# Two stacks of mixer layers with attention, retrieved experts and feed-forward

A Trainium2 kernel in raw Bass, and a series of changes to it. Each change is traced through the code, then its result is given.

The kernel runs two layers of a first mixer with attention, gates and a product-key expert lookup, then two layers of a second mixer with attention, Fourier, pooling, convolution and feed-forward parts. Weights stream by DMA through a ring of four blocks of 16 tiles, paced by `block_full` and `block_free`. The tensor engine fills four PSUM banks in the item order of `ITEMS` and adds one to `bank_full` per item; the scalar or vector engine empties item m and adds one to `bank_free[m % 4]`. For the experts, Pool gathers picked rows into eight slots, the vector engine forms dot products and diagonal weights, the scalar engine applies Gelu, and the tensor engine accumulates into `y_acc`. Explicit semaphores order every hand-over, and the phases share one `arena`.

## The inputs

The reference program's inputs, by name, type and shape:

~~~text
x: float32 [1, 256, 1024]
norm_mix: float32 [2, 1024]
w_in: float32 [2, 1024, 4352]
gate_bias: float32 [2, 2, 1024]
qk_norm: float32 [2, 4, 64]
na_rpb: float32 [2, 8, 15, 31]
swa_sink: float32 [2, 8]
w_branch_na: float32 [2, 512, 1024]
w_branch_swa: float32 [2, 512, 1024]
w_out: float32 [2, 1024, 1024]
norm_ffn: float32 [2, 1024]
peer_query: float32 [2, 1024, 2048]
peer_sub_keys: float32 [2, 2, 128, 128]
peer_down: float32 [2, 16384, 1024]
peer_up: float32 [2, 16384, 1024]
c_2: float32 [1, 1024]
ctx_2: float32 [1, 256, 1024]
c_ctx_2: float32 [1024]
w_mod_2: float32 [2, 1024, 6144]
b_mod_2: float32 [2, 6144]
g_norm1_2: float32 [2, 1024]
g_norm2_2: float32 [2, 1024]
w_in_2: float32 [2, 1024, 1536]
q_norm_g_2: float32 [2, 64]
k_norm_g_2: float32 [2, 64]
w_fourier_2: float32 [2, 256, 256]
conv_dw_w_2: float32 [2, 31, 256]
conv_dw_b_2: float32 [2, 256]
conv_ln_g_2: float32 [2, 256]
conv_ln_b_2: float32 [2, 256]
w_conv_pw_2: float32 [2, 256, 256]
w_pool_2: float32 [2, 4, 64, 64]
pool_scale_2: float32 [2, 256]
w_out_2: float32 [2, 1024, 1024]
w_ffn_in_2: float32 [2, 1024, 5632]
w_ffn_out_2: float32 [2, 2816, 1024]
~~~

## The kernel

This version passes the check below. Parts that the changes do not touch are left out, as marked.

~~~python
import math
from contextlib import ExitStack
import numpy as np
import concourse.bass as bass
from concourse import mybir
FP32 = mybir.dt.float32
U32 = mybir.dt.uint32
ALU = mybir.AluOpType
ACT = mybir.ActivationFunctionType
AX = mybir.AxisListType
P = 128
D = 1024
KD = D // P
T = 256
TT = T // P
DEPTH = 2
EPS = 1e-6
HD = 64
NA_HEADS = 8
GQA_HEADS = 8
GRID_W = 64
GRID_H = T // GRID_W
WIN_ROWS, WIN_COLS = 8, 16
SWA_WINDOW = 128
THETA = 10000.0
KEYS = 128
TOPK = 16
PEER_HEADS = 8
HALVES = 2 * PEER_HEADS
CONV = 31
CONV_PAD = CONV // 2
POOL_WINDOWS = (2, 4, 8, 16)
D_FF = 2816
KF = D_FF // P
N_MOD = 6 * KD
SCALE = HD ** -0.5
MASKED = -1e30
BT = 16
RING = 4
N_QK1, N_V1, N_GATE = 13, 5, 2 * KD
N_FM2, N_TM2 = 9, 3
WIDE = 4
TM_WIDE = WIDE
MOD_PAD = P // WIDE
MOD_ROUNDS = N_MOD // (WIDE * WIDE)
MOD_STEPS = MOD_ROUNDS * KD
MOD_NORM, MOD_HEADS, MOD_MERGE, MOD_FFN = 4, 4, 4, 4
MOD_UNITS = range(0, N_GATE, 2)
GQA_ORDER = [h for pair in zip(range(4), range(4, 8)) for h in pair]
ATT2_ORDER = [0, 2, 1, 3]
def columns(parts):
    at, out = 0, {}
    for name, n in parts:
        out[name] = (at, n)
        at += n
    return out, at
# ... lines 57 to 62 left out
C2, C2_N = columns([
    ("ones_c", P), ("rot2", P), ("cos2", 2 * T), ("sin2", 2 * T), ("dft_d", 2 * P), ("dft_n", 2 * TT * T),
    ("pool", len(POOL_WINDOWS) * TT * T)]
    + [(f"{n}{l}", w) for l in range(DEPTH) for n, w in (
        ("g1", KD), ("g2", KD), ("g_q", 1), ("g_k", 1), ("dw_w", 2 * CONV), ("dw_b", 2),
        ("ln_g", 2), ("ln_b", 2), ("pool_scale", 2))])
TILES_MIX1 = N_MOD * KD + (N_QK1 + N_V1 + N_GATE) * KD + 2 * KD * 4 + KD * KD + HALVES * KD
TILES_L2 = (N_FM2 + TM_WIDE) * KD + 4 + 4 + 2 + KD * KD + 2 * KF * KD + KD * KF
def blocks(tiles):
    return -(-tiles // BT)
BLOCKS_L1 = blocks(TILES_MIX1)
N_BLOCKS = -(-DEPTH * (BLOCKS_L1 + blocks(TILES_L2)) // RING) * RING
SLOTS = PEER_HEADS * TOPK
PICKS = TT * SLOTS
HEADS = TT * PEER_HEADS
ROWS = 8
GROUP = 2
GROUPS = PICKS // GROUP
TILE_GROUPS = SLOTS // GROUP
Y_AT = 4
def item_table():
    at, table = 0, {}
    def add(name, n=1):
        nonlocal at
        table.setdefault(name, []).extend(range(at, at + n))
        at += n
    def attention(name, units, beside=None):
        for u in range(min(2, units)):
            add(name + "S")
        for u in range(units):
            add(name + "T")
            if u + 2 < units:
                add(name + "S")
            if beside:
                add(beside)
            add(name + "O")
    for l in range(DEPTH):
        for name, n in (("norm", 1), ("qk", 7), ("headnorm", 7), ("val", 3), ("rot", 3)):
            add(f"{name}{l}", n)
        attention(f"att{l}", N_GATE, f"gate{l}")
        add(f"branch{l}", 8)
        for name, n in (("out", 4), ("fnorm", 1), ("query", 8), ("score", 8), ("ytr", 2 * TT)):
            add(f"{name}{l}", n)
    for l in range(DEPTH):
        for name, n in (("norm2_", 1), ("fm", 9),
                        ("tm", 2 * TT), ("hn2_", 3), ("rot2_", 2)):
            add(f"{name}{l}", n)
        if l == 0:
            attention(f"attc{l}", 4)
        attention(f"attx{l}", 8)
        streams = 2 if l == 0 else 1
        for name, n in (("dft", 3 * streams), ("four", 2), ("pool", 2 * streams), ("plin", 2),
                        ("mean", 1), ("var", 1), ("pw", 2), ("out2_", 8), ("fnorm2_", 1),
                        ("ffn", 2 * KF), ("ffo", 8)):
            add(f"{name}{l}", n)
    return table
ITEMS = item_table()
# ... lines 120 to 128 left out
def program(nc, stream, consts1, consts2, x_in, ctx_in, na_bias, experts, out):
    ctx = ExitStack()
    with ctx:
        def sb(name, shape, dt=FP32):
            return ctx.enter_context(nc.sbuf_tensor(name, shape, dt))
# ... lines 134 to 143 left out
        work = [ctx.enter_context(nc.psum_tensor(f"work{b}", [P, 512], FP32)) for b in range(4)]
# ... lines 145 to 147 left out
        acc = ctx.enter_context(nc.psum_tensor("acc", [P, 2 * D], FP32))
# ... lines 149 to 151 left out
        def carve(*shape):
            n = math.prod(shape)
            view = arena[:, used[0]:used[0] + n]
            used[0] += n
            assert used[0] <= KEYS * T, used[0]
            if len(shape) == 2:
                return view.rearrange("p (a b) -> p a b", b=shape[1])
            if len(shape) == 3:
                return view.rearrange("p (a b c) -> p a b c", b=shape[1], c=shape[2])
            return view
# ... lines 162 to 167 left out
        gates = carve(N_GATE, T)
        bias1 = carve(NA_HEADS, 2 * T)
        prob = carve(3, 2 * T)
        prob_t = carve(2, 2 * T)
        o1 = carve(8, T)
        merged = carve(KD, T)
        mtmp = carve(2, 2 * T)
        rnorm = carve(2 * T)
        used[0] = 0
        rows = carve(ROWS, 2 * D)
        qp = carve(HALVES, T)
        sc = carve(TT, HALVES, KEYS)
        sc_rest = carve(KEYS)
        sv = carve(2, TOPK)
        si_f = carve(2, TOPK)
        si = carve(2, TOPK).bitcast(U32)
        cand = carve(TOPK, TOPK)
        cand_rest = carve(TOPK * TOPK)
        top = carve(TOPK)
# ... lines 187 to 191 left out
        expert_f = carve(TOPK)
        expert = carve(PICKS).bitcast(U32)
        expd = carve(PICKS)
        ssum = carve(HEADS)
        gate = carve(PICKS)
        dot = carve(PICKS)
        gel = carve(PICKS)
# ... lines 199 to 229 left out
        mix_lo = mixed.rearrange("p (k t) -> p k t", t=2 * T)
        mix_hi = h1[:, :, :].rearrange("p k t -> p (k t)").rearrange("p (k t) -> p k t", t=2 * T)
        csq = small[:, 0:4 * T].rearrange("p (a b) -> p a b", b=2 * T)
        ab = small[:, 0:4 * T].rearrange("p (a b) -> p a b", b=2 * T)
# ... lines 234 to 236 left out
        def k1(name, l=""):
            at, n = C1[f"{name}{l}"]
            return c1[:, at:at + n]
        def k2(name, l=""):
            at, n = C2[f"{name}{l}"]
            return c2[:, at:at + n]
        sems = {}
        def sem(name):
            if name not in sems:
                sems[name] = ctx.enter_context(nc.semaphore(name))
            return sems[name]
        block_full = [sem(f"block_full{s}") for s in range(RING)]
        block_free = [sem(f"block_free{s}") for s in range(RING)]
        rows_full = [sem(f"rows_full{s}") for s in range(ROWS)]
        rows_free = [sem(f"rows_free{s}") for s in range(ROWS)]
        bank_full = sem("bank_full")
        bank_free = [sem(f"bank_free{b}") for b in range(4)]
        def copied(eng, name, j):
            m = ITEMS[name][j]
            eng.wait_ge(bank_free[m % 4], m // 4 + 1)
        class Steps:
            def __init__(self, eng, name):
                self.eng, self.own, self.n = eng, f"{name}_step", {}
            def step(self, ins, name=None, last=True):
                name = name or self.own
                self.n[name] = self.n.get(name, 0) + 1
                ins.then_inc(sem(name), 1)
                if last:
                    self.eng.wait_ge(sem(name), self.n[name])
            def need(self, name, n):
                self.eng.wait_ge(sem(name), n)
            def full(self, name, j=0):
                m = ITEMS[name][j]
                self.eng.wait_ge(bank_full, m + 1)
                return work[m % 4]
            def free(self, ins, name, j=0):
                m = ITEMS[name][j]
                ins.then_inc(bank_free[m % 4], 1)
                self.eng.wait_ge(bank_free[m % 4], m // 4 + 1)
        block = ctx.enter_context(nc.Block())
# ... lines 277 to 307 left out
        def mix2(n):
            return mix_lo[:, n, :] if n < 4 else mix_hi[:, n - 4, :]
        @block.sync
        def _(sp):
            sp.dma_start(x1[:, :, :], x_in.rearrange("k p t -> p k t")).then_inc(sem("x_loaded"), 16)
            for s in range(RING):
                sp.dma_start(ring[:, s, :, :].rearrange("p a b -> p (a b)"), stream[s, :, :])\
                  .then_inc(block_full[s], 16)
            with sp.Fori(1, N_BLOCKS // RING) as i:
                for s in range(RING):
                    sp.wait_ge(block_free[s], i)
                    sp.dma_start(ring[:, s, :, :].rearrange("p a b -> p (a b)"),
                                 stream[bass.ds(i * RING + s, 1), :, :].rearrange("a p n -> p (a n)"))\
                      .then_inc(block_full[s], 16)
            copied(sp, f"ffo{DEPTH - 1}", KD - 1)
            sp.dma_start(out.rearrange("k p t -> p k t"), x2[:, :, T:2 * T]).then_inc(sem("stored"), 16)
            sp.wait_ge(sem("stored"), 16)
        @block.gpsimd
        def _(pool):
            pool.memset(sc_t[:, :, :], 0.0).then_inc(sem("sc_zero"), 1)
            pool.dma_start(c1[:, :], consts1[:, :]).then_inc(sem("c1_loaded"), 16)
            for l in range(DEPTH):
                if l:
                    copied(pool, f"ytr{l - 1}", 2 * TT - 1)
                pool.dma_start(bias1[:, :, :].rearrange("p a b -> p (a b)"), na_bias[l, :, :])\
                    .then_inc(sem("bias_loaded"), 16)
                for n in range(PICKS):
                    if n % TOPK == 0:
                        pool.wait_ge(sem(f"picked{l}"), n // TOPK + 1)
                    m = l * PICKS + n
                    if m >= ROWS:
                        pool.wait_ge(rows_free[m % ROWS], m // ROWS)
                    pool.indirect_dma_start(rows[:, m % ROWS, :], None, experts[l],
                                            bass.IndirectOffsetOnAxis(ap=expert[:, n:n + 1], axis=0))\
                        .then_inc(rows_full[m % ROWS], 16)
            copied(pool, f"ytr{DEPTH - 1}", 2 * TT - 1)
            pool.dma_start(c2[:, :], consts2[:, :]).then_inc(sem("c2_loaded"), 16)
            pool.dma_start(x2[:, :, 0:T], ctx_in.rearrange("k p t -> p k t")).then_inc(sem("ctx_loaded"), 16)
            pool.memset(glu[:, :, :, :], 0.0).then_inc(sem("glu_zero"), 1)
        @block.tensor
        def _(pe):
            at = [0]
            owed = []
            def mm(o, w, r, start=True, stop=True, inc=None, **kw):
                ins = nc.tensor.matmul(o, w, r, start=start, stop=stop, **kw)
                if inc is not None:
                    ins.then_inc(inc, 1)
                elif owed:
                    ins.then_inc(owed.pop(0), 1)
                return ins
            def tile():
                b, j = divmod(at[0], BT)
                if j == 0:
                    pe.wait_ge(block_full[b % RING], 16 * (b // RING + 1))
                at[0] += 1
                return ring[:, b % RING, j, :]
            def read(n=1):
                for end in range(at[0] - n + 1, at[0] + 1):
                    if end % BT == 0:
                        owed.append(block_free[(end // BT - 1) % RING])
            def tiles(n):
                b, j = divmod(at[0], BT)
                assert j + n <= BT
                if j == 0:
                    pe.wait_ge(block_full[b % RING], 16 * (b // RING + 1))
                at[0] += n
                return ring[:, b % RING, j:j + n, :].rearrange("p a b -> p (a b)")
            def align():
                n = -at[0] % BT
                at[0] += n
                read(n)
            def bank(name, j=0):
                m = ITEMS[name][j]
                if m >= 4:
                    pe.wait_ge(bank_free[m % 4], m // 4)
                return work[m % 4]
            def group(o, n_k, rhs, last, first=None):
                for k in range(n_k):
                    w = tile()
                    if first:
                        pe.wait_ge(sem(first[0]), first[1] * (k + 1))
                    read_inc = last and k == n_k - 1
                    mm(o, w, rhs(k), k == 0, k == n_k - 1, inc=bank_full if read_inc else None)
                    read()
# ... lines 392 to 402 left out
            def square_sum(name, ready, ones, src, n_k, cols):
                b = bank(name)
                pe.wait_ge(sem(ready), 1)
                for k in range(n_k):
                    mm(b[:, 0:cols], ones, src(k), k == 0, k == n_k - 1,
                       inc=bank_full if k == n_k - 1 else None)
            def transpose_to(o, src, ident, inc=None):
                ins = nc.tensor.transpose(o, src, ident)
                if inc is not None:
                    ins.then_inc(inc, 1)
            def attention(name, units, prob_, prob_t_, ready, beside=None, more=None):
                pe.wait_ge(sem(ready[0]), ready[1])
                copied(pe, *ready[2:])
                for kind, u in attention_order(len(units)):
                    if kind == "G":
                        if beside:
                            group(bank(beside, u)[:, 0:T], KD, lambda k: h1[:, k, :], True)
                            if u in MOD_UNITS:
                                more(1)
                        continue
                    un = units[u]
                    b = bank(f"{name}{kind}", u)
                    nq, nk = len(un["q"]), un["nk"]
                    if kind == "S":
                        for g in range(nq):
                            mm(b[:, g * nk:(g + 1) * nk], un["q"][g], un["k"],
                               inc=bank_full if g == nq - 1 else None)
                    elif kind == "T":
                        pe.wait_ge(sem(f"{name}_prob"), u + 1)
                        for g in range(nq):
                            for kt in range(nk // P):
                                transpose_to(b[:, (kt * nq + g) * P:(kt * nq + g + 1) * P],
                                             prob_[:, u % 3, g * nk + kt * P:g * nk + (kt + 1) * P],
                                             k1("ident"),
                                             bank_full if (g == nq - 1 and kt == nk // P - 1) else None)
                    else:
                        copied(pe, f"{name}T", u)
                        base = un["base"]
                        for kt in range(nk // P):
                            mm(b[base:base + HD, 0:nq * P], un["v"][kt],
                               prob_t_[:, u % 2, kt * nq * P:(kt + 1) * nq * P],
                               kt == 0, kt == nk // P - 1, inc=bank_full if kt == nk // P - 1 else None)
            pe.wait_ge(sem("c1_loaded"), 16)
            for l in range(DEPTH):
# ... lines 447 to 459 left out
                def mod_turn(r):
                    pe.wait_ge(sem(f"mod_row{l}"), r + 1)
                    if r:
                        pe.wait_ge(sem(f"mod_set{l}"), r)
                    for i in range(WIDE):
                        o = (MOD_ROUNDS * WIDE + i) * P
                        transpose_to(acc[:, o:o + P], mod_row[:, r % 2, i * P:(i + 1) * P], k1("ident"),
                                     sem(f"mod_turned{l}") if i == WIDE - 1 else None)
# ... lines 468 to 523 left out
                def add_up(t):
                    for a in range(2):
                        b = bank(f"ytr{l}", 2 * t + a)
                        pe.wait_ge(sem(f"y_row{l}"), 2 * t + a + 1)
                        for i in range(4):
                            transpose_to(b[:, i * P:(i + 1) * P], y_row[:, (4 * a + i) * P:(4 * a + i + 1) * P],
                                         k1("ident"), bank_full if i == 3 else None)
                for t in range(TT):
                    if t:
                        pe.wait_ge(sem(f"dotted{l}"), t * TILE_GROUPS)
                    else:
                        pe.wait_ge(sem(f"mod_set{l}"), MOD_ROUNDS)
                    for k in range(KD):
                        transpose_to(tok[:, k * P:(k + 1) * P], h1[:, k, t * P:(t + 1) * P], k1("ident"),
                                     sem(f"tok{l}") if k == KD - 1 else None)
                    if t:
                        pe.wait_ge(sem(f"y_row{l}"), 2 * t)
                    for j in range(SLOTS):
                        if t and j == Y_AT:
                            add_up(t - 1)
                        n = t * SLOTS + j
                        s = (l * PICKS + n) % ROWS
                        pe.wait_ge(sem(f"weighed{l}"), n + 1)
                        for a in range(2):
                            mm(y_acc[:, a * 512:(a + 1) * 512], diag[:, s, :], rows[:, s, D + a * 512:D + (a + 1) * 512],
                               j == 0, j == SLOTS - 1, inc=rows_free[s] if a else None)
                add_up(TT - 1)
            pe.wait_ge(sem("c2_loaded"), 16)
            for l in range(DEPTH):
                lo = 0 if l == 0 else T
                n_c = 2 * T - lo
                square_sum(f"norm2_{l}", f"sq2_{l}", k1("ones_d"), lambda k: h2[:, k, :], KD, 2 * T)
                for n in range(N_FM2):
                    c = 0 if n == 2 else lo
                    b = bank(f"fm{l}", n)
                    group(b[:, c:2 * T], KD, lambda k: h2[:, k, c:2 * T], True,
                          (f"h2_{l}", 2) if n == 0 else None)
                ws = [tiles(TM_WIDE) for _ in range(KD)]
                for t in range(2 * TT):
                    n = (N_TM2 if t >= lo // P else 1) * P
                    b = bank(f"tm{l}", t)
                    for k in range(KD):
                        mm(b[:, 0:n], h2[:, k, t * P:(t + 1) * P], ws[k][:, 0:n], k == 0, k == KD - 1,
                           inc=bank_full if k == KD - 1 else None)
                read(KD * TM_WIDE)
# ... lines 569 to 654 left out
            for s in range(RING):
                pe.wait_ge(block_full[s], at_end)
        def flat(ap):
            return ap.rearrange("p a b -> p (a b)")
        @block.scalar
        def _(act):
            A = Steps(act, "act")
            f = nc.scalar.activation
            def attention(name, units, prob_, prob_t_, beside=None):
                def exps(u):
                    un = units[u]
                    nq, nk, s = len(un["q"]), un["nk"], u % 3
                    A.need(f"{name}_score", u + 1)
                    if un["sink"] is not None:
                        for g in range(nq):
                            A.step(f(sink_e[:, s, g:g + 1], un["sink"], ACT.Exp, bias=neg_mx[:, s, g:g + 1]))
                    for g in range(nq):
                        c = prob_[:, s, g * nk:(g + 1) * nk]
                        A.step(f(c, c, ACT.Exp, bias=neg_mx[:, s, g:g + 1], accum_out=total[:, s, g:g + 1]),
                               f"{name}_exp")
                exps(0)
                for u, un in enumerate(units):
                    if u + 1 < len(units):
                        exps(u + 1)
                    base, nq = un["base"], len(un["q"])
                    b = A.full(f"{name}T", u)
                    A.free(f(prob_t_[:, u % 2, :], b[:, :], ACT.Copy), f"{name}T", u)
                    if beside:
                        b = A.full(beside, u)
                        A.free(f(gates[:, u, :], b[:, 0:T], ACT.Copy), beside, u)
                    b = A.full(f"{name}O", u)
                    A.free(f(un["o"], b[base:base + HD, 0:nq * P], ACT.Copy), f"{name}O", u)
            A.need("c1_loaded", 16)
            A.need("sc_zero", 1)
            A.step(f(sc_t[:, :, 0:2], k1("cond").rearrange("p (k s) -> p k s", s=2), ACT.Silu), "cond_silu")
            A.need("x_loaded", 16)
            for l in range(DEPTH):
                def mod_copy(r):
                    A.need(f"mod_full{l}", r + 1)
                    if r >= 2:
                        A.need(f"mod_turned{l}", r - 1)
                    A.step(f(mod_row[:, r % 2, :], acc[:, r * 512:(r + 1) * 512], ACT.Copy), f"mod_row{l}")
                if l:
                    copied(act, f"ytr{l - 1}", 2 * TT - 1)
                A.step(f(flat(h1[:, :, :]), flat(x1[:, :, :]), ACT.Square), f"sq_mix{l}")
                b = A.full(f"norm{l}")
                A.free(f(rnorm[:, 0:T], b[:, 0:T], ACT.Sqrt, bias=k1("eps")), f"norm{l}")
                for j in range(7):
                    w = 2 * T if j < 6 else T
                    b = A.full(f"qk{l}", j)
                    raw = flat(raw1[:, 2 * j:2 * j + 2, :])[:, 0:w]
                    A.free(f(raw, b[:, 0:w], ACT.Copy), f"qk{l}", j)
                    A.step(f(sq1[:, j, 0:w], raw, ACT.Square), f"sq_head{l}")
                for j in range(7):
                    w = 2 * T if j < 6 else T
                    b = A.full(f"headnorm{l}", j)
                    A.free(f(rs1[:, j, 0:w], b[:, 0:w], ACT.Sqrt, bias=k1("eps")), f"headnorm{l}", j)
                for t in range(TT):
                    b = A.full(f"val{l}", t)
                    A.free(f(v1[:, t, 0:WIDE * P], b[:, :], ACT.Copy), f"val{l}", t)
                b = A.full(f"val{l}", TT)
                A.free(f(v1[:, :, WIDE * P:], b[:, 0:T].rearrange("p (a b) -> p a b", b=P), ACT.Copy), f"val{l}", TT)
                mod_copy(0)
                attention(f"att{l}", units1(l), prob, prob_t, f"gate{l}")
                mod_copy(1)
                for j in range(KD // 2):
                    for n in (2 * j, 2 * j + 1, KD + 2 * j, KD + 2 * j + 1):
                        A.step(f(gates[:, n, :], gates[:, n, :], ACT.Sigmoid,
                                 bias=k1("gate_bias", l)[:, n:n + 1]), f"gated{l}")
                copied(act, f"out{l}", 3)
                A.step(f(flat(h1[:, :, :]), flat(x1[:, :, :]), ACT.Square), f"sq_ffn{l}")
                mod_copy(2)
                b = A.full(f"fnorm{l}")
                A.free(f(rnorm_f, b[:, 0:T], ACT.Sqrt, bias=k1("eps")), f"fnorm{l}")
                for j in range(8):
                    b = A.full(f"query{l}", j)
                    A.free(f(flat(qp[:, 2 * j:2 * j + 2, :]), b[:, :], ACT.Copy), f"query{l}", j)
                for j in range(8):
                    t, quad = divmod(j, 4)
                    b = A.full(f"score{l}", j)
                    A.free(f(flat(sc[:, t, 4 * quad:4 * quad + 4, :]), b[:, :], ACT.Copy), f"score{l}", j)
                def gates_of(h):
                    c = slice(h * TOPK, (h + 1) * TOPK)
                    A.need(f"logit{l}", h + 1)
                    A.step(f(expd[:, c], expd[:, c], ACT.Exp, accum_out=ssum[:, h:h + 1]), f"expd{l}")
                gates_of(0)
                gates_of(1)
                for q in range(GROUPS):
                    A.need(f"dotted{l}", q + 1)
                    c = slice(q * GROUP, (q + 1) * GROUP)
                    A.step(f(gel[:, c], dot[:, c], ACT.Gelu), f"gelu{l}")
                    h, at_end = divmod((q + 1) * GROUP, TOPK)
                    if at_end == 0 and h + 1 < HEADS:
                        gates_of(h + 1)
                    if (q + 1) % TILE_GROUPS == 0:
                        m = l * PICKS + (q + 1) * GROUP - 1
                        act.wait_ge(rows_free[m % ROWS], m // ROWS + 1)
                        for a in range(2):
                            o = slice(a * 512, (a + 1) * 512)
                            A.step(f(y_row[:, o], y_acc[:, o], ACT.Copy), f"y_row{l}")
            A.need("c2_loaded", 16)
            A.need("ctx_loaded", 16)
            A.need("x_copied", 1)
            for l in range(DEPTH):
                lo = 0 if l == 0 else T
                mod = mods[:, l, :, :]
                cols = [slice(s * T, (s + 1) * T) for s in range(2)]
                if l:
                    copied(act, f"ffo{l - 1}", KD - 1)
                A.step(f(flat(h2[:, :, :]), flat(x2[:, :, :]), ACT.Square), f"sq2_{l}")
                b = A.full(f"norm2_{l}")
                A.free(f(rnorm2, b[:, :], ACT.Sqrt, bias=k1("eps")), f"norm2_{l}")
                def shift(scaled, done, chunk, s0):
                    for k in range(KD):
                        for s in range(s0, 2):
                            A.need(scaled, k * (2 - s0) + s - s0 + 1)
                            c = h2[:, k, cols[s]]
                            A.step(f(c, c, ACT.Identity, bias=mod[:, chunk * KD + k, s:s + 1]), done, last=False)
                shift(f"hs2_{l}", f"h2_{l}", 0, 0)
                for n in range(N_FM2):
                    c = slice(0 if n == 2 else lo, 2 * T)
                    b = A.full(f"fm{l}", n)
                    if n < 3:
                        A.free(f(raw2[:, n, c], b[:, c], ACT.Copy), f"fm{l}", n)
                        A.step(f(sq2[:, n, c], raw2[:, n, c], ACT.Square), f"sq_head2_{l}")
                    elif n < 5:
                        A.free(f(f2[:, n - 3, c], b[:, c], ACT.Copy), f"fm{l}", n)
                    elif n < 7:
                        A.free(f(ca[:, n - 5, c], b[:, c], ACT.Copy), f"fm{l}", n)
# ... lines 784 to 810 left out
                for s in range(lo // T, 2):
                    for g in range(2):
                        j = 2 * (s - lo // T) + g
                        b = A.full(f"pool{l}", j)
                        f(zp[0:HD, g, cols[s]], b[0:HD, 0:T], ACT.Copy)
                        A.free(f(zp[HD:P, g, cols[s]], b[HD:P, T:2 * T], ACT.Copy), f"pool{l}", j)
                for g in range(2):
                    b = A.full(f"plin{l}", g)
                    A.free(f(mix2(6 + g)[:, c], b[:, c], ACT.Identity, scale=k2("pool_scale", l)[:, g:g + 1]),
                           f"plin{l}", g)
                copied(act, f"mean{l}", 0)
                for g in range(2):
                    A.step(f(csq[:, g, c], cv[:, g, c], ACT.Square), f"csq{l}")
                b = A.full(f"var{l}")
                A.free(f(rnorm2[:, c], b[:, c], ACT.Sqrt, bias=k1("eps")), f"var{l}")
                for g in range(2):
                    A.need(f"conv_normed{l}", g + 1)
                    A.step(f(cs[:, g, c], cv[:, g, c], ACT.Silu, scale=k2("ln_g", l)[:, g:g + 1],
                             bias=k2("ln_b", l)[:, g:g + 1]), f"cs{l}")
                for g in range(2):
                    b = A.full(f"pw{l}", g)
                    A.free(f(mix2(4 + g)[:, c], b[:, c], ACT.Copy), f"pw{l}", g)
                copied(act, f"out2_{l}", KD - 1)
                A.step(f(h2[:, :, c], x2[:, :, c], ACT.Square), f"sqf2_{l}")
                b = A.full(f"fnorm2_{l}")
                A.free(f(rnorm2[:, c], b[:, 0:2 * T - lo], ACT.Sqrt, bias=k1("eps")), f"fnorm2_{l}")
                shift(f"hsf2_{l}", f"hf2_{l}", 3, lo // T)
                for j in range(KF):
                    b = A.full(f"ffn{l}", 2 * j)
                    if j >= 2:
                        copied(act, f"ffn{l}", 2 * (j - 2) + 1)
                    A.free(f(silu_a[:, j % 2, c], b[:, c], ACT.Silu), f"ffn{l}", 2 * j)
        @block.vector
        def _(dve):
            V = Steps(dve, "dve")
            v = nc.vector
            def stt(o, a, s, b, op0=ALU.mult, op1=ALU.mult):
                return v.scalar_tensor_tensor(o, a, s, b, op0, op1)
            def attention(name, units, prob_):
                def score(u):
                    un = units[u]
                    nq, s = len(un["q"]), u % 3
                    b = V.full(f"{name}S", u)
                    if un["bias"] is not None:
                        V.free(stt(prob_[:, s, :], b[:, :], SCALE, un["bias"], ALU.mult, ALU.add), f"{name}S", u)
                    else:
                        V.free(v.tensor_scalar(prob_[:, s, :], b[:, :], SCALE, None, ALU.mult), f"{name}S", u)
                    V.step(v.tensor_reduce(mx[:, s, 0:nq], prob_[:, s, :].rearrange("p (a b) -> p a b", a=nq),
                                           AX.X, ALU.max))
                    if un["sink"] is not None:
                        V.step(v.tensor_scalar(neg_mx[:, s, 0:nq], mx[:, s, 0:nq], un["sink"], -1.0,
                                               ALU.max, ALU.mult), f"{name}_score")
                    else:
                        V.step(v.tensor_scalar(neg_mx[:, s, 0:nq], mx[:, s, 0:nq], -1.0, None, ALU.mult),
                               f"{name}_score")
                def normalise(u):
                    un = units[u]
                    nq, nk, s = len(un["q"]), un["nk"], u % 3
                    V.need(f"{name}_exp", sum(len(units[x]["q"]) for x in range(u + 1)))
                    if un["sink"] is not None:
                        V.step(v.tensor_tensor(total[:, s, 0:nq], total[:, s, 0:nq], sink_e[:, s, 0:nq], ALU.add))
                    V.step(v.reciprocal(total[:, s, 0:nq], total[:, s, 0:nq]))
                    for g in range(nq):
                        c = prob_[:, s, g * nk:(g + 1) * nk]
                        ins = v.tensor_scalar(c, c, total[:, s, g:g + 1], None, ALU.mult)
                        if g == nq - 1:
                            V.step(ins, f"{name}_prob")
                score(0)
                for u in range(len(units)):
                    if u + 1 < len(units):
                        score(u + 1)
                    normalise(u)
            V.need("c1_loaded", 16)
            for l in range(DEPTH):
                def normalise_features(item, r, g, done):
                    copied(dve, item, 0)
                    V.step(v.reciprocal(r, r))
                    for k in range(KD):
                        V.step(stt(h1[:, k, :], x1[:, k, :], g[:, k:k + 1], r), done, last=False)
# ... lines 890 to 928 left out
                def add_to_residual(item):
                    for j in range(4):
                        b = V.full(item, j)
                        c = flat(x1[:, 2 * j:2 * j + 2, :])
                        V.free(v.tensor_tensor(c, b[:, :], c, ALU.add), item, j)
                mod_set(1)
                add_to_residual(f"out{l}")
                normalise_features(f"fnorm{l}", rnorm_f, k1("g_ffn", l), f"h_ffn{l}")
                mod_set(2)
                def top16(values, rest, src, indices):
                    V.step(v.max(values[:, 0:8], src))
                    V.step(v.max_index(indices[:, 0:8], values[:, 0:8], src))
                    V.step(v.match_replace(rest, values[:, 0:8], src, -3.0e38))
                    V.step(v.max(values[:, 8:16], rest))
                    V.step(v.max_index(indices[:, 8:16], values[:, 8:16], rest))
                def rank(n):
                    t, h = divmod(n, PEER_HEADS)
                    c = slice(n * TOPK, (n + 1) * TOPK)
                    copied(dve, f"score{l}", 4 * t + h // 2)
                    for half in range(2):
                        top16(sv[:, half, :], sc_rest, sc[:, t, 2 * h + half, :], si[:, half, :])
                        yield
                    V.step(v.tensor_copy(si_f[:, :, :], si[:, :, :]))
                    V.step(v.tensor_tensor(cand[:, :, :], sv[:, 0, :].unsqueeze(2).broadcast_to([P, TOPK, TOPK]),
                                           sv[:, 1, :].unsqueeze(1).broadcast_to([P, TOPK, TOPK]), ALU.add))
                    yield
                    top16(top, cand_rest, flat(cand[:, :, :]), sel)
                    yield
                    V.step(v.tensor_single_scalar(place_i[:, 0, :], sel, 4, ALU.logical_shift_right), last=False)
                    V.step(v.tensor_single_scalar(place_i[:, 1, :], sel, 15, ALU.bitwise_and))
                    V.step(v.tensor_copy(place_f, flat(place_i[:, :, :])))
                    V.step(v.tensor_tensor(eq[:, :, :], place_f.unsqueeze(2).broadcast_to([P, 2 * TOPK, TOPK]),
                                           k1("iota16").unsqueeze(1).broadcast_to([P, 2 * TOPK, TOPK]), ALU.is_equal))
                    yield
                    four = eq[:, :, :].rearrange("p (a k) b -> p a k b", a=2)
                    V.step(v.tensor_tensor(four, four, si_f[:, :, :].unsqueeze(2).broadcast_to([P, 2, TOPK, TOPK]),
                                           ALU.mult))
                    V.step(v.tensor_reduce(key, eq[:, :, :], AX.X, ALU.add))
                    yield
                    V.step(stt(expert_f, key[:, 0:TOPK], float(KEYS), key[:, TOPK:2 * TOPK], ALU.mult, ALU.add))
                    V.step(v.tensor_copy(expert[:, c], expert_f), f"picked{l}")
                    V.step(v.tensor_scalar(expd[:, c], top, top[:, 0:1], None, ALU.subtract), f"logit{l}")
                    yield
                def gates_of(n):
                    c = slice(n * TOPK, (n + 1) * TOPK)
                    V.need(f"expd{l}", n + 1)
                    V.step(v.reciprocal(ssum[:, n:n + 1], ssum[:, n:n + 1]))
                    V.step(v.tensor_scalar(gate[:, c], expd[:, c], ssum[:, n:n + 1], None, ALU.mult))
                def dots(q):
                    V.need(f"tok{l}", q // TILE_GROUPS + 1)
                    for n in range(q * GROUP, (q + 1) * GROUP):
                        m = l * PICKS + n
                        V.need(f"rows_full{m % ROWS}", 16 * (m // ROWS + 1))
                        ins = v.scalar_tensor_tensor(product[:, n % 2, :], rows[:, m % ROWS, 0:D], 1.0, tok, ALU.mult,
                                                     ALU.mult, accum_out=dot[:, n:n + 1])
                    V.step(ins, f"dotted{l}")
                def weigh(q):
                    V.need(f"gelu{l}", q + 1)
                    for n in range(q * GROUP, (q + 1) * GROUP):
                        v.tensor_scalar(diag[:, (l * PICKS + n) % ROWS, :], k1("ident"), gel[:, n:n + 1],
                                        gate[:, n:n + 1], ALU.mult, ALU.mult).then_inc(sem(f"weighed{l}"), 1)
                def add_up(t):
                    for a in range(2):
                        b = V.full(f"ytr{l}", 2 * t + a)
                        o = x1[:, 4 * a:4 * a + 4, t * P:(t + 1) * P]
                        V.free(v.tensor_tensor(o, b[:, :].rearrange("p (a b) -> p a b", b=P), o, ALU.add),
                               f"ytr{l}", 2 * t + a)
                for n in range(2):
                    for _ in rank(n):
                        pass
                for q in range(GROUPS):
                    n, part = divmod(q * GROUP, TOPK)
                    if part == 0:
                        gates_of(n)
# ... lines 1003 to 1023 left out
                def normalise_streams(item, gs, done, s0):
                    copied(dve, item, 0)
                    r = rnorm2[:, s0 * T:2 * T]
                    V.step(v.reciprocal(r, r))
                    for k in range(KD):
                        for s in range(s0, 2):
                            V.step(stt(h2[:, k, cols[s]], x2[:, k, cols[s]], gs[:, k, s:s + 1],
                                       rnorm2[:, cols[s]]), done, last=False)
# ... lines 1032 to 1089 left out
def tiles_of(w, order):
    k, n = w.shape
    t = w.reshape(k // P, P, n // P, P)
    t = t.transpose(2, 0, 1, 3) if order == "n" else t.transpose(0, 2, 1, 3)
    return t.reshape(-1, P, P)
def head_columns(start, order):
    return [start + h * HD + d for h in order for d in range(HD)]
# ... lines 1097 to 1099 left out
    def put(w, order="n"):
        parts.append(tiles_of(w, order))
    def align():
        n = sum(p.shape[0] for p in parts)
        if n % BT:
            parts.append(np.zeros((-n % BT, P, P), np.float32))
# ... lines 1106 to 1110 left out
        def mod_steps(n):
            parts.append(mod_tiles[mod_at[0] * WIDE * WIDE:(mod_at[0] + n) * WIDE * WIDE])
            mod_at[0] += n
# ... lines 1114 to 1175 left out
def per_partition(v):
    return v.reshape(-1, P).T
def pack(table, width, values):
    out = np.zeros((P, width), np.float32)
    for name, (at, n) in table.items():
        out[:, at:at + n] = values[name]
    return out
def first_constants(a):
# ... lines 1184 to 1193 left out
    v["iota16"] = np.tile(np.arange(TOPK), (P, 1))
    inv = (np.float32(THETA) ** (-np.arange(half, dtype=np.float32) / half)).astype(np.float32)
    ang = (np.arange(T, dtype=np.float32)[None, :] * inv[:, None]).astype(np.float32)
    v["cos1"] = np.tile(np.cos(ang), (4, 2))
    v["sin1"] = np.tile(np.sin(ang), (4, 2))
# ... lines 1199 to 1205 left out
    v["na_mask"] = np.tile(np.where(inside, 0.0, MASKED), (2, 2 * GRID_H))
    v["eps"] = np.full((P, 1), EPS)
    v["cond"] = np.stack([per_partition(a["c_ctx_2"]), per_partition(a["c_2"][0])], axis=2).reshape(P, 2 * KD)
    for l in range(DEPTH):
# ... lines 1210 to 1212 left out
        v[f"g_qk{l}"] = np.tile(a["qk_norm"][l].T, (2, 1))
        v[f"gate_bias{l}"] = per_partition(a["gate_bias"][l].reshape(-1))
        v[f"sink{l}"] = np.tile(a["swa_sink"][l][GQA_ORDER], (P, 1))
        v[f"sub_keys{l}"] = a["peer_sub_keys"][l].transpose(2, 0, 1).reshape(P, 2 * KEYS)
    return pack(C1, C1_N, v)
def second_constants(a):
# ... lines 1219 to 1231 left out
    v["cos2"] = np.tile(np.cos(ang), (2, 2))
    v["sin2"] = np.tile(np.sin(ang), (2, 2))
# ... lines 1234 to 1248 left out
    for l in range(DEPTH):
        v[f"g1{l}"] = per_partition(a["g_norm1_2"][l])
        v[f"g2{l}"] = per_partition(a["g_norm2_2"][l])
        v[f"g_q{l}"] = np.tile(a["q_norm_g_2"][l], 2)[:, None]
        v[f"g_k{l}"] = np.tile(a["k_norm_g_2"][l], 2)[:, None]
# ... lines 1254 to 1259 left out
def bias_array(rpb):
    tok = np.arange(T)
    r, c = tok // GRID_W, tok % GRID_W
    dr = r[None, :] - r[:, None] + WIN_ROWS - 1
    dc = np.clip(c[None, :] - c[:, None] + WIN_COLS - 1, 0, 2 * WIN_COLS - 2)
    full = rpb[:, :, dr, dc].reshape(DEPTH, NA_HEADS, TT, P, T)
    return full.transpose(0, 3, 1, 2, 4).reshape(DEPTH, P, NA_HEADS * TT * T)
def kernel(**inputs):
    import concourse.bacc as bacc
    from concourse.bass_utils import run_bass_kernel_spmd
    a = {name: np.asarray(value) for name, value in inputs.items()}
    arrays = {
        "stream": stream_array(a),
        "consts1": first_constants(a),
        "consts2": second_constants(a),
        "x_in": a["x"][0].T.reshape(KD, P, T),
        "ctx_in": a["ctx_2"][0].T.reshape(KD, P, T),
        "na_bias": bias_array(a["na_rpb"]),
        **{f"experts{l}": np.concatenate([a["peer_down"][l], a["peer_up"][l]], axis=1) for l in range(DEPTH)},
    }
    arrays = {name: np.ascontiguousarray(value) for name, value in arrays.items()}
    nc = bacc.Bacc("TRN2", target_bir_lowering=False, num_devices=1)
    args = [nc.dram_tensor(name, value.shape, FP32, kind="ExternalInput").ap() for name, value in arrays.items()]
    out = nc.dram_tensor("out", (KD, P, T), FP32, kind="ExternalOutput").ap()
    program(nc, *args[:6], args[6:], out)
    r = run_bass_kernel_spmd(nc, [arrays], core_ids=[0])
    return np.ascontiguousarray(r.results[0]["out"].reshape(D, T).T.reshape(1, T, D))
~~~

## The check

Each version is built for the chip and then run in the instruction-level simulator with its race detector on. The run must end, and the outputs must be finite and agree with the reference within bounds. A version can fail by a data race (a PSUM bank conflict among them), a semaphore race, a deadlock, NaN or inf, wrong values, a read of memory that it has not written, or a refusal by the build. The simulator fills memory that was never written with NaN and refuses most reads of bytes that still belong to an earlier tile.

## Change 1, to the kernel above

~~~diff
--- before.py
+++ after.py
@@ -77,6 +77,7 @@
 HEADS = TT * PEER_HEADS
 ROWS = 8
 GROUP = 2
+UP_BEHIND = 2
 GROUPS = PICKS // GROUP
 TILE_GROUPS = SLOTS // GROUP
 Y_AT = 4
@@ -174,7 +175,8 @@
         mtmp = carve(2, 2 * T)
         rnorm = carve(2 * T)
         used[0] = 0
-        rows = carve(ROWS, 2 * D)
+        down = carve(ROWS, D)
+        up = carve(ROWS, D)
         qp = carve(HALVES, T)
         sc = carve(TT, HALVES, KEYS)
         sc_rest = carve(KEYS)
@@ -247,7 +249,8 @@
             return sems[name]
         block_full = [sem(f"block_full{s}") for s in range(RING)]
         block_free = [sem(f"block_free{s}") for s in range(RING)]
-        rows_full = [sem(f"rows_full{s}") for s in range(ROWS)]
+        down_full = [sem(f"down_full{s}") for s in range(ROWS)]
+        up_full = [sem(f"up_full{s}") for s in range(ROWS)]
         rows_free = [sem(f"rows_free{s}") for s in range(ROWS)]
         bank_full = sem("bank_full")
         bank_free = [sem(f"bank_free{b}") for b in range(4)]
@@ -331,15 +334,25 @@
                     copied(pool, f"ytr{l - 1}", 2 * TT - 1)
                 pool.dma_start(bias1[:, :, :].rearrange("p a b -> p (a b)"), na_bias[l, :, :])\
                     .then_inc(sem("bias_loaded"), 16)
+                def fetch_up(n):
+                    m = l * PICKS + n
+                    if m >= ROWS:
+                        pool.wait_ge(rows_free[m % ROWS], m // ROWS)
+                    pool.indirect_dma_start(up[:, m % ROWS, :], None, experts[2 * l + 1],
+                                            bass.IndirectOffsetOnAxis(ap=expert[:, n:n + 1], axis=0))\
+                        .then_inc(up_full[m % ROWS], 16)
                 for n in range(PICKS):
                     if n % TOPK == 0:
                         pool.wait_ge(sem(f"picked{l}"), n // TOPK + 1)
-                    m = l * PICKS + n
-                    if m >= ROWS:
-                        pool.wait_ge(rows_free[m % ROWS], m // ROWS)
-                    pool.indirect_dma_start(rows[:, m % ROWS, :], None, experts[l],
+                    if n >= ROWS:
+                        pool.wait_ge(sem(f"dotted{l}"), (n - ROWS) // GROUP + 1)
+                    pool.indirect_dma_start(down[:, (l * PICKS + n) % ROWS, :], None, experts[2 * l],
                                             bass.IndirectOffsetOnAxis(ap=expert[:, n:n + 1], axis=0))\
-                        .then_inc(rows_full[m % ROWS], 16)
+                        .then_inc(down_full[(l * PICKS + n) % ROWS], 16)
+                    if n >= UP_BEHIND:
+                        fetch_up(n - UP_BEHIND)
+                for n in range(PICKS - UP_BEHIND, PICKS):
+                    fetch_up(n)
             copied(pool, f"ytr{DEPTH - 1}", 2 * TT - 1)
             pool.dma_start(c2[:, :], consts2[:, :]).then_inc(sem("c2_loaded"), 16)
             pool.dma_start(x2[:, :, 0:T], ctx_in.rearrange("k p t -> p k t")).then_inc(sem("ctx_loaded"), 16)
@@ -544,8 +557,9 @@
                         n = t * SLOTS + j
                         s = (l * PICKS + n) % ROWS
                         pe.wait_ge(sem(f"weighed{l}"), n + 1)
+                        pe.wait_ge(up_full[s], 16 * ((l * PICKS + n) // ROWS + 1))
                         for a in range(2):
-                            mm(y_acc[:, a * 512:(a + 1) * 512], diag[:, s, :], rows[:, s, D + a * 512:D + (a + 1) * 512],
+                            mm(y_acc[:, a * 512:(a + 1) * 512], diag[:, s, :], up[:, s, a * 512:(a + 1) * 512],
                                j == 0, j == SLOTS - 1, inc=rows_free[s] if a else None)
                 add_up(TT - 1)
             pe.wait_ge(sem("c2_loaded"), 16)
@@ -978,14 +992,17 @@
                     V.need(f"tok{l}", q // TILE_GROUPS + 1)
                     for n in range(q * GROUP, (q + 1) * GROUP):
                         m = l * PICKS + n
-                        V.need(f"rows_full{m % ROWS}", 16 * (m // ROWS + 1))
-                        ins = v.scalar_tensor_tensor(product[:, n % 2, :], rows[:, m % ROWS, 0:D], 1.0, tok, ALU.mult,
+                        V.need(f"down_full{m % ROWS}", 16 * (m // ROWS + 1))
+                        ins = v.scalar_tensor_tensor(product[:, n % 2, :], down[:, m % ROWS, :], 1.0, tok, ALU.mult,
                                                      ALU.mult, accum_out=dot[:, n:n + 1])
                     V.step(ins, f"dotted{l}")
                 def weigh(q):
                     V.need(f"gelu{l}", q + 1)
                     for n in range(q * GROUP, (q + 1) * GROUP):
-                        v.tensor_scalar(diag[:, (l * PICKS + n) % ROWS, :], k1("ident"), gel[:, n:n + 1],
+                        m = l * PICKS + n
+                        if m >= ROWS:
+                            V.need(f"rows_free{m % ROWS}", m // ROWS)
+                        v.tensor_scalar(diag[:, m % ROWS, :], k1("ident"), gel[:, n:n + 1],
                                         gate[:, n:n + 1], ALU.mult, ALU.mult).then_inc(sem(f"weighed{l}"), 1)
                 def add_up(t):
                     for a in range(2):
@@ -1275,7 +1292,7 @@
         "x_in": a["x"][0].T.reshape(KD, P, T),
         "ctx_in": a["ctx_2"][0].T.reshape(KD, P, T),
         "na_bias": bias_array(a["na_rpb"]),
-        **{f"experts{l}": np.concatenate([a["peer_down"][l], a["peer_up"][l]], axis=1) for l in range(DEPTH)},
+        **{f"experts_{n}{l}": a[f"peer_{n}"][l] for l in range(DEPTH) for n in ("down", "up")},
     }
     arrays = {name: np.ascontiguousarray(value) for name, value in arrays.items()}
     nc = bacc.Bacc("TRN2", target_bir_lowering=False, num_devices=1)
~~~

The change splits the ring `rows` into `down` and `up`, each gathered by its own indirect DMA, with `up` issued `UP_BEHIND` picks later, and adds waits before the matmuls and in `weigh`. Two things are to be checked: whether every `down` slot is refilled only after `dots` has read it, and whether the waits on `dotted`, `rows_free`, `up_full` and `weighed` form no cycle between the queues.

`dots(q)` reads the `down` slots of picks 2q and 2q+1, and its second product adds one to `dotted{l}`. Pool refills the slot of pick n once `dotted{l}` is `(n - ROWS) // GROUP + 1`: pick 8 waits for 1, and pick 255 for 124, which covers pick 247. Layer 1's first eight picks skip that wait, but Pool has passed `copied(pool, f"ytr{l - 1}", 2 * TT - 1)`; that bank needs `y_row0` at 4, which follows `dotted0` at 128. Every refill follows its reader.

On Pool's queue `down` n stands behind `fetch_up(n - 3)`, which needs the matmuls of pick n-11. The kernel's own gather of pick n needed those of n-8, so the vector order already allows this. `weigh` of n follows `dots` of n, so `up` n-8 is issued and pick n-8 is weighed; its matmuls lack nothing. At the tile change `up` 127 stands behind `picked{l}` at 9. `dots(64)` needs row 128 and hence the same count, so that rank precedes its wait on `tok{l}`. No circle closes.

Verdict: it passes the check.

Result: the version passed the check.

## Change 2, on top of change 1

~~~diff
--- before.py
+++ after.py
@@ -999,10 +999,7 @@
                 def weigh(q):
                     V.need(f"gelu{l}", q + 1)
                     for n in range(q * GROUP, (q + 1) * GROUP):
-                        m = l * PICKS + n
-                        if m >= ROWS:
-                            V.need(f"rows_free{m % ROWS}", m // ROWS)
-                        v.tensor_scalar(diag[:, m % ROWS, :], k1("ident"), gel[:, n:n + 1],
+                        v.tensor_scalar(diag[:, (l * PICKS + n) % ROWS, :], k1("ident"), gel[:, n:n + 1],
                                         gate[:, n:n + 1], ALU.mult, ALU.mult).then_inc(sem(f"weighed{l}"), 1)
                 def add_up(t):
                     for a in range(2):
~~~

The change removes from `weigh` the wait on `rows_free`, so that the write of a `diag` slot follows only the wait on `gelu`. Two things are to be checked: whether the remaining waits order each write of a `diag` slot after the matmuls that read it `ROWS` picks earlier, and whether the second layer's first writes of `diag` follow the first layer's last matmuls.

The matmuls of a pick read `diag[:, s, :]`, and the second one adds to `rows_free[s]`. `weigh` rewrites that slot eight picks later. Its wait on `gelu{l}` leads back to `dots(q)`, which waits on `tok{l}` and `down_full`. Apart from the scalar engine's wait at the end of each tile, only Pool waits on `rows_free`, in `fetch_up`. Pick 9 reuses slot 1 of pick 1. Pool sees that slot freed in trip 11, after `down` 11 is issued, so the first signal behind it that the vector engine awaits is that of `down` 12, in `dots(6)`. `weigh(4)` requires only `dots(4)`.

Running `dots` ahead cannot close this gap everywhere: `weigh(127)` has no later `dots`. `down` 255 stands behind `fetch_up(252)`, which saw pick 244 freed, while pick 255 overwrites the slot of pick 247. A `diag` write can meet a matmul still reading the slot.

In layer 1, `dots(0)` waits for `tok1`, whose transposes follow all matmuls of layer 0. The Trainium skill's TensorE page states that matmuls complete in program order, so those writes are ordered; the race lies inside a layer.

Verdict: it fails with a data race.

Result: the version failed with a data race.

~~~text
RaceCondition: Single-core race (core 0)
WRITE(arena) without proper synchronization with prior op READ(arena) which is PE instruction #826, but this WRITE is only synchronized with PE instructions through #824.
Prior Instruction I-5292 :  PE Matmult out=[dt.float32@acc_set+512:[[2048, 128], [1, 512]]] in=[dt.float32@arena_set+9728:[[32768, 128], [1, 512]], dt.float32@arena_set+29440:[[32768, 128], [1, 128]]] start_tensor_calc=False stop_tensor_calc=False tile_size=(128, 128) tile_position=(0, 0)  update:S[rows_free1]++1
[cut]
~~~

## Change 3, to the kernel above

~~~diff
--- before.py
+++ after.py
@@ -694,9 +694,11 @@
                     if r >= 2:
                         A.need(f"mod_turned{l}", r - 1)
                     A.step(f(mod_row[:, r % 2, :], acc[:, r * 512:(r + 1) * 512], ACT.Copy), f"mod_row{l}")
-                if l:
-                    copied(act, f"ytr{l - 1}", 2 * TT - 1)
-                A.step(f(flat(h1[:, :, :]), flat(x1[:, :, :]), ACT.Square), f"sq_mix{l}")
+                for j in range(KD // 2):
+                    if l:
+                        copied(act, f"ytr{l - 1}", 2 * (TT - 1) + j // 2)
+                    A.step(f(flat(h1[:, 2 * j:2 * j + 2, :]), flat(x1[:, 2 * j:2 * j + 2, :]), ACT.Square),
+                           f"sq_mix{l}", last=False)
                 b = A.full(f"norm{l}")
                 A.free(f(rnorm[:, 0:T], b[:, 0:T], ACT.Sqrt, bias=k1("eps")), f"norm{l}")
                 for j in range(7):
@@ -721,18 +723,20 @@
                     for n in (2 * j, 2 * j + 1, KD + 2 * j, KD + 2 * j + 1):
                         A.step(f(gates[:, n, :], gates[:, n, :], ACT.Sigmoid,
                                  bias=k1("gate_bias", l)[:, n:n + 1]), f"gated{l}")
-                copied(act, f"out{l}", 3)
-                A.step(f(flat(h1[:, :, :]), flat(x1[:, :, :]), ACT.Square), f"sq_ffn{l}")
+                for j in range(KD // 2):
+                    copied(act, f"out{l}", j)
+                    A.step(f(flat(h1[:, 2 * j:2 * j + 2, :]), flat(x1[:, 2 * j:2 * j + 2, :]), ACT.Square),
+                           f"sq_ffn{l}", last=False)
                 mod_copy(2)
                 b = A.full(f"fnorm{l}")
                 A.free(f(rnorm_f, b[:, 0:T], ACT.Sqrt, bias=k1("eps")), f"fnorm{l}")
-                for j in range(8):
-                    b = A.full(f"query{l}", j)
-                    A.free(f(flat(qp[:, 2 * j:2 * j + 2, :]), b[:, :], ACT.Copy), f"query{l}", j)
-                for j in range(8):
-                    t, quad = divmod(j, 4)
-                    b = A.full(f"score{l}", j)
-                    A.free(f(flat(sc[:, t, 4 * quad:4 * quad + 4, :]), b[:, :], ACT.Copy), f"score{l}", j)
+                def query(h):
+                    b = A.full(f"query{l}", h)
+                    A.free(f(flat(qp[:, 2 * h:2 * h + 2, :]), b[:, :], ACT.Copy), f"query{l}", h)
+                def score(h):
+                    b = A.full(f"score{l}", h)
+                    A.free(f(sc[:, :, 2 * h:2 * h + 2, :].rearrange("p t a k -> p t (a k)"),
+                             b[:, :].rearrange("p (t a) -> p t a", t=TT), ACT.Copy), f"score{l}", h)
                 def gates_of(h):
                     c = slice(h * TOPK, (h + 1) * TOPK)
                     A.need(f"logit{l}", h + 1)
~~~

The change squares `x1` into `h1` in four parts, each with its own increment of `sq_mix` or `sq_ffn`, and turns the `query` and `score` copy loops into functions of one head. Two things are to be checked: whether `square_sum` reads each part of `h1` only after its square has completed, and whether every `query` and `score` bank is copied to `qp` or `sc` and freed.

Each of the four `A.step` calls adds one to `sq_mix{l}` when its own square completes. The first covers `h1[:, 0:2, :]`, the second `h1[:, 2:4, :]`, and `last=False` makes the scalar engine wait for none of them. `square_sum` waits once, with `pe.wait_ge(sem(ready), 1)`, and then runs `KD` = 8 matmuls over `src(k)`. A count of 1 says that k = 0 and k = 1 are written. The matmul at k = 2 reads what the second square writes, and no wait stands between them. `sq_ffn{l}` likewise goes from one increment to four against a wait of 1.

`query(h)` and `score(h)` are defined, but the scalar code from there through the loop over `GROUPS` calls neither. No such bank is copied or freed, so `rank(0)` could never pass its `copied(dve, f"score{l}", ...)` and the scalar engine would stay at `gates_of(0)`, waiting for `logit{l}`. That second fault lies later: layer 0 opens with the squares, so the unordered read of `h1` is met first.

Verdict: it fails with a data race.

Result: the version failed with a data race.

~~~text
RaceCondition: Single-core race (core 0)
READ(h1) without proper synchronization with prior op WRITE(h1) which is Activation instruction #3, but this READ is only synchronized with Activation instructions through #2.
Prior Instruction I-8140 : ACT Activation out=[dt.float32@h1_set+512:[[2048, 128], [1, 512]]] in=[dt.float32@x1_set+512:[[2048, 128], [1, 512]], 0, 1, 0] func=ActivationFunctionType.Square  update:S[sq_mix0]++1
Current Instruction I-2188 :  PE Matmult out=[dt.float32@work0_set:[[512, 128], [1, 256]]] in=[dt.float32@h1_set+512:[[2048, 128], [1, 256]], dt.float32@c1_set:[[3289, 128], [1, 128]]] start_tensor_calc=False stop_tensor_calc=False tile_size=(128, 128) tile_position=(0, 0) 
~~~

## Change 4, to the kernel above

~~~diff
--- before.py
+++ after.py
@@ -77,9 +77,14 @@
 HEADS = TT * PEER_HEADS
 ROWS = 8
 GROUP = 2
+UP_BEHIND = 2
 GROUPS = PICKS // GROUP
 TILE_GROUPS = SLOTS // GROUP
+SIDE = 4
 Y_AT = 4
+EARLY = (6, 7)
+EARLY_SLOTS = 4
+QUERY_ORDER = ["query"] + ["query", "score"] * (PEER_HEADS - 1) + ["score"]
 def item_table():
     at, table = 0, {}
     def add(name, n=1):
@@ -101,8 +106,11 @@
             add(f"{name}{l}", n)
         attention(f"att{l}", N_GATE, f"gate{l}")
         add(f"branch{l}", 8)
-        for name, n in (("out", 4), ("fnorm", 1), ("query", 8), ("score", 8), ("ytr", 2 * TT)):
+        for name, n in (("out", 4), ("fnorm", 1)):
             add(f"{name}{l}", n)
+        for name in QUERY_ORDER:
+            add(f"{name}{l}")
+        add(f"ytr{l}", 2 * TT)
     for l in range(DEPTH):
         for name, n in (("norm2_", 1), ("fm", 9),
                         ("tm", 2 * TT), ("hn2_", 3), ("rot2_", 2)):
~~~

The change adds several constants and makes `item_table` number the `query` and `score` items alternately, as `QUERY_ORDER` lists them. Two things are to be checked: whether the tensor engine fills these items in the order of `ITEMS`, so that `bank_full` at `m + 1` stands for item `m`, and whether every wait on `bank_free` can be met in the order in which the engines fill and copy the banks.

Layer 0 numbers 21 items up to `rot0`, 64 for attention and gates, 8 `branch0`, 4 `out0` and 1 `fnorm0`, so the first `query0` is item 98. With `QUERY_ORDER` the queries become 98, 99, 101, 103, 105, 107 and so on, and the scores take the remaining numbers up to 113. The tensor code is untouched; it was in step with the count when `query0` was 98 to 105 and `score0` 106 to 113, so it fills all eight queries first. `bank_full` is a plain count: after the fourth query, item 103, it is 102.

That 102 lets the scalar engine copy item 101, which frees bank 1 for item 105. The fifth query brings `bank_full` to 103. The sixth is item 107 in bank 3 and waits for `bank_free[3]` at 26. Items 3, 7, up to 99 gave 25; the 26th must come from copying item 103. The scalar engine is at that copy, and `A.full` wants `bank_full` at 104, which only the sixth query would supply. Tensor and scalar engines wait for each other.

Verdict: it deadlocks.

Result: the version deadlocked.

~~~text
DeadlockException: Deadlock detected!
simulate(): machine quiescent with 7 timeline(s) still parked — deadlock:
  Core 0: PE waits for ACT, ACT waits for PE.
  The program has branches, so an instruction said to be still to come may never run.
  Core 0: PE is stuck at I-3137 (EventSemaphore, just before kernel.py:360): bank_free3 (Sem128) is 25 and must be >= 26. ACT I-8523 (Activation, kernel.py:739) would add 1, but ACT is stuck at it; 95 more instructions would add to it.
  Core 0: ACT is stuck at I-8523 (Activation, kernel.py:739): bank_full (Sem124) is 103 and must be >= 104. PE I-3153 (Matmult, kernel.py:360) would add 1, but comes 16 instructions after I-3137, where PE is stuck; 383 more instructions would add to it.
[cut]
~~~

## Change 5, to the kernel above

~~~diff
--- before.py
+++ after.py
@@ -759,9 +759,10 @@
                 lo = 0 if l == 0 else T
                 mod = mods[:, l, :, :]
                 cols = [slice(s * T, (s + 1) * T) for s in range(2)]
-                if l:
-                    copied(act, f"ffo{l - 1}", KD - 1)
-                A.step(f(flat(h2[:, :, :]), flat(x2[:, :, :]), ACT.Square), f"sq2_{l}")
+                for k in range(KD):
+                    if l:
+                        copied(act, f"ffo{l - 1}", k)
+                    A.step(f(h2[:, k, :], x2[:, k, :], ACT.Square), f"sq2_{l}", last=False)
                 b = A.full(f"norm2_{l}")
                 A.free(f(rnorm2, b[:, :], ACT.Sqrt, bias=k1("eps")), f"norm2_{l}")
                 def shift(scaled, done, chunk, s0):
@@ -830,8 +831,9 @@
                 for g in range(2):
                     b = A.full(f"pw{l}", g)
                     A.free(f(mix2(4 + g)[:, c], b[:, c], ACT.Copy), f"pw{l}", g)
-                copied(act, f"out2_{l}", KD - 1)
-                A.step(f(h2[:, :, c], x2[:, :, c], ACT.Square), f"sqf2_{l}")
+                for k in range(KD):
+                    copied(act, f"out2_{l}", k)
+                    A.step(f(h2[:, k, c], x2[:, k, c], ACT.Square), f"sqf2_{l}", last=False)
                 b = A.full(f"fnorm2_{l}")
                 A.free(f(rnorm2[:, c], b[:, 0:2 * T - lo], ACT.Sqrt, bias=k1("eps")), f"fnorm2_{l}")
                 shift(f"hsf2_{l}", f"hf2_{l}", 3, lo // T)
@@ -944,7 +946,7 @@
                 def rank(n):
                     t, h = divmod(n, PEER_HEADS)
                     c = slice(n * TOPK, (n + 1) * TOPK)
-                    copied(dve, f"score{l}", 4 * t + h // 2)
+                    copied(dve, f"score{l}", h)
                     for half in range(2):
                         top16(sv[:, half, :], sc_rest, sc[:, t, 2 * h + half, :], si[:, half, :])
                         yield
~~~

The change squares `x2` into `h2` one `k` at a time, each with its own wait and increment, and makes `rank` wait for `score` item `h`. Two things are to be checked: whether the waits in `rank` cover the copy that writes the part of `sc` it reads for both values of `t`, and whether `square_sum` reads each `h2[:, k, :]` only after its square has completed.

`score` item 4t + quad is copied to `sc[:, t, 4 * quad:4 * quad + 4, :]`, and `rank(n)` reads halves 2h and 2h + 1, so it needs item 4t + h // 2. It now waits for item h. The scalar loop copies items 0 to 7 in order, and `A.free` waits for each copy before the next, so for t = 0 item h covers item h // 2. For t = 1 and h = 0 the wait names item 0 while item 4 is needed. But `picked{l}` and `logit{l}` are counted in head order, so `rank(7)` comes earlier on the vector queue, and it waited for item 7. This place holds.

`sq2_{l}` now receives eight increments, one for each k, and `last=False` drops the scalar engine's own wait. `square_sum(f"norm2_{l}", f"sq2_{l}", ...)` still does one `pe.wait_ge(sem(ready), 1)` and then reads `h2[:, k, :]` for all eight k. A count of 1 covers k = 0 alone. In layer 0 the matmul at k = 1 reads bytes that the second square writes, with no wait between them.

Verdict: it fails with a data race.

Result: the version failed with a data race.

~~~text
RaceCondition: Single-core race (core 0)
READ(arena) without proper synchronization with prior op WRITE(arena) which is Activation instruction #617, but this READ is only synchronized with Activation instructions through #616.
Prior Instruction I-9872 : ACT Activation out=[dt.float32@arena_set+6656:[[32768, 128], [1, 512]]] in=[dt.float32@arena_set+2560:[[32768, 128], [1, 512]], 0, 1, 0] func=ActivationFunctionType.Square  update:S[sq2_0]++1
Current Instruction I-5933 :  PE Matmult out=[dt.float32@work0_set:[[512, 128], [1, 512]]] in=[dt.float32@arena_set+6656:[[32768, 128], [1, 512]], dt.float32@c1_set:[[3289, 128], [1, 128]]] start_tensor_calc=False stop_tensor_calc=False tile_size=(128, 128) tile_position=(0, 0) 
~~~
